# Operands of the small GpSimd instruction issued before each indirect gather and scatter in the expert phase

A Trainium2 kernel in raw Bass, reviewed for correctness before it was run.

## The reference

~~~python
import math
import jax, jax.numpy as jnp
from jax import lax
import numpy as np
D_MODEL = 1024
BATCH = 1
SEQ = 2048
DEPTH = 1
CHUNK = 64
N_META = 16
PREFIX_LEN = 128
HEAD_DIM = 64
A_HEADS = 8
A_KV_HEADS = 2
A_GROUP = A_HEADS // A_KV_HEADS
WINDOW = 128
WINDOW_CHUNKS = WINDOW // CHUNK
B_HEADS = 8
Q_BLOCK = 128
D_MIX = (A_HEADS + B_HEADS) * HEAD_DIM
N_BUCKETS = 32
MAX_DISTANCE = 128
N_GROUPS = 4
EXPERTS_PER_GROUP = 8
N_EXPERTS = N_GROUPS * EXPERTS_PER_GROUP
TOP_K_IN_GROUP = 2
D_EXPERT = 512
MOE_BLOCK = 128
LN_EPS = 1e-5
DN_ALPHA = (2 * DEPTH) ** 0.25
DN_BETA = (8 * DEPTH) ** -0.25
N_IN = 2 * A_HEADS * 0 + A_HEADS * HEAD_DIM + 2 * A_KV_HEADS * HEAD_DIM + 3 * B_HEADS * HEAD_DIM + B_HEADS
kernel_name = "hybrid_swa_sink_fox_hmoe_block"
def layer_norm(x, g, b):
    xf = x.astype(jnp.float32)
    mu = jnp.mean(xf, -1, keepdims=True)
    var = jnp.mean(jnp.square(xf - mu), -1, keepdims=True)
    y = (xf - mu) * lax.rsqrt(var + LN_EPS)
    return (y * g.astype(jnp.float32) + b.astype(jnp.float32)).astype(x.dtype)
def t5_bucket(rel):
    half = N_BUCKETS // 2
    max_exact = half // 2
    n = jnp.abs(rel)
    nf = jnp.maximum(n, 1).astype(jnp.float32)
    large = max_exact + (jnp.log(nf / max_exact) / math.log(MAX_DISTANCE / max_exact)
                         * (half - max_exact)).astype(jnp.int32)
    large = jnp.minimum(large, half - 1)
    return jnp.where(rel > 0, half, 0) + jnp.where(n < max_exact, n, large)
def chunk_band(t):
    lead, ncp = t.shape[0], t.shape[1]
    meta = jnp.broadcast_to(t[:, :1, :N_META], (lead, ncp, N_META) + t.shape[3:])
    segs = [meta]
    for j in range(WINDOW_CHUNKS - 1, 0, -1):
        segs.append(jnp.concatenate([jnp.zeros_like(t[:, :j]), t[:, :-j]], axis=1))
    segs.append(t)
    return jnp.concatenate(segs, axis=2)
def to_padded(t):
    filler = jnp.zeros((t.shape[0], PREFIX_LEN - N_META) + t.shape[2:], t.dtype)
    return jnp.concatenate([t[:, :N_META], filler, t[:, N_META:]], axis=1)
def from_padded(t):
    return jnp.concatenate([t[:, :N_META], t[:, PREFIX_LEN:]], axis=1)
def sliding_sink_attention(q, k, v, sinks, rel_bias, pos, key_real):
    b, lp, _ = q.shape
    ncp = lp // CHUNK
    qc = q.reshape(b, ncp, CHUNK, A_KV_HEADS, A_GROUP, HEAD_DIM)
    kb = chunk_band(k.reshape(b, ncp, CHUNK, A_KV_HEADS, HEAD_DIM))
    vb = chunk_band(v.reshape(b, ncp, CHUNK, A_KV_HEADS, HEAD_DIM))
    kbl = kb.shape[2]
    s = jnp.einsum('bcqhgd,bckhd->bchgqk', qc, kb).astype(jnp.float32) * (HEAD_DIM ** -0.5)
    qpos = pos.reshape(ncp, CHUNK)
    kpos = chunk_band(qpos[None])[0]
    bucket = t5_bucket(kpos[:, None, :] - qpos[:, :, None])
    bias = rel_bias.astype(jnp.float32)[bucket]
    bias = bias.reshape(ncp, CHUNK, kbl, A_KV_HEADS, A_GROUP).transpose(0, 3, 4, 1, 2)
    kmask = chunk_band(key_real.reshape(1, ncp, CHUNK))[0].at[:, :N_META].set(True)
    s = jnp.where(kmask[None, :, None, None, None, :], s + bias[None], -jnp.inf)
    sink = jnp.broadcast_to(sinks.astype(jnp.float32).reshape(1, 1, A_KV_HEADS, A_GROUP, 1, 1),
                            s.shape[:-1] + (1,))
    p = jax.nn.softmax(jnp.concatenate([s, sink], axis=-1), axis=-1)[..., :-1]
    o = jnp.einsum('bchgqk,bckhd->bcqhgd', p.astype(v.dtype), vb)
    return o.reshape(b, lp, A_HEADS * HEAD_DIM)
def forgetting_attention(q, k, v, log_f, key_valid):
    b, lp, _ = q.shape
    q = q.reshape(b, lp, B_HEADS, HEAD_DIM)
    k = k.reshape(b, lp, B_HEADS, HEAD_DIM)
    v = v.reshape(b, lp, B_HEADS, HEAD_DIM)
    cum = jnp.swapaxes(jnp.cumsum(log_f, axis=1), 1, 2)
    idx = jnp.arange(lp)
    outs = []
    for i in range(lp // Q_BLOCK):
        lo, hi = i * Q_BLOCK, (i + 1) * Q_BLOCK
        s = jnp.einsum('bqhd,bkhd->bhqk', q[:, lo:hi], k[:, :hi]).astype(jnp.float32) * (HEAD_DIM ** -0.5)
        s = s + cum[:, :, lo:hi, None] - cum[:, :, None, :hi]
        mask = (idx[None, :hi] <= idx[lo:hi, None]) & key_valid[None, :hi]
        p = jax.nn.softmax(jnp.where(mask, s, -jnp.inf), axis=-1)
        outs.append(jnp.einsum('bhqk,bkhd->bqhd', p.astype(v.dtype), v[:, :hi]))
    return jnp.concatenate(outs, axis=1).reshape(b, lp, B_HEADS * HEAD_DIM)
def hierarchical_moe(h, w_rg, b_rg, w_re, b_re, w_e_gate, w_e_up, w_e_down):
    b, l, d = h.shape
    xt = h.reshape(-1, d)
    m = xt.shape[0]
    xf = xt.astype(jnp.float32)
    g_logits = xf @ w_rg.astype(jnp.float32) + b_rg.astype(jnp.float32)
    g_prob = jax.nn.softmax(g_logits, axis=-1)
    g_idx = jnp.argmax(g_logits, axis=-1)
    g_w = jnp.take_along_axis(g_prob, g_idx[:, None], axis=1)
    e_logits = (xf @ w_re.astype(jnp.float32) + b_re.astype(jnp.float32)).reshape(m, N_GROUPS, EXPERTS_PER_GROUP)
    e_sel = jnp.take_along_axis(e_logits, g_idx[:, None, None], axis=1)[:, 0]
    top_v, top_i = lax.top_k(e_sel, TOP_K_IN_GROUP)
    gate = jax.nn.softmax(top_v, axis=-1) * g_w
    expert = g_idx[:, None].astype(jnp.int32) * EXPERTS_PER_GROUP + top_i.astype(jnp.int32)
    n_assign = m * TOP_K_IN_GROUP
    flat_e = expert.reshape(-1)
    flat_tok = jnp.repeat(jnp.arange(m, dtype=jnp.int32), TOP_K_IN_GROUP)
    flat_g = gate.reshape(-1).astype(h.dtype)
    order = jnp.argsort(flat_e)
    se = flat_e[order]
    counts = jnp.bincount(flat_e, length=N_EXPERTS)
    padded = (counts + MOE_BLOCK - 1) // MOE_BLOCK * MOE_BLOCK
    start = jnp.cumsum(counts) - counts
    pend = jnp.cumsum(padded)
    pstart = pend - padded
    dest = pstart[se] + jnp.arange(n_assign, dtype=jnp.int32) - start[se]
    nb = (n_assign + N_EXPERTS * (MOE_BLOCK - 1) + MOE_BLOCK - 1) // MOE_BLOCK
    prows = nb * MOE_BLOCK
    row_tok = jnp.zeros((prows,), jnp.int32).at[dest].set(flat_tok[order])
    row_g = jnp.zeros((prows,), h.dtype).at[dest].set(flat_g[order])
    blk_e = jnp.minimum(jnp.searchsorted(pend, jnp.arange(nb, dtype=jnp.int32) * MOE_BLOCK, side='right'),
                        N_EXPERTS - 1)
    xs = xt[row_tok].reshape(nb, MOE_BLOCK, d)
    def expert_block(args):
        xb, e = args
        hid = jax.nn.silu(xb @ w_e_gate[e]) * (xb @ w_e_up[e])
        return hid @ w_e_down[e]
    ys = lax.map(expert_block, (xs, blk_e))
    y = jnp.zeros_like(xt).at[row_tok].add(ys.reshape(prows, d) * row_g[:, None])
    return y.reshape(b, l, d)
def setup_inputs(seed: int = 0) -> dict:
    key = jax.random.key(seed)
    ks = jax.random.split(key, 24)
    f32 = jnp.float32
    def nrm(k, shape, scale):
        return jax.random.normal(k, shape, f32) * scale
    return {
        'x': nrm(ks[0], (BATCH, SEQ, D_MODEL), 1.0),
        'meta': nrm(ks[1], (N_META, D_MODEL), 1.0),
        'ln_in_g': 1.0 + nrm(ks[2], (D_MODEL,), 0.02),
        'ln_in_b': nrm(ks[3], (D_MODEL,), 0.02),
        'rel_bias': nrm(ks[4], (N_BUCKETS, A_HEADS), 0.5),
        'w_in': nrm(ks[5], (DEPTH, D_MODEL, N_IN), D_MODEL ** -0.5),
        'b_f': jnp.linspace(1.0, 6.0, B_HEADS, dtype=f32)[None, :] + nrm(ks[6], (DEPTH, B_HEADS), 0.1),
        'sinks': nrm(ks[7], (DEPTH, A_HEADS), 0.5),
        'w_o': nrm(ks[8], (DEPTH, D_MIX, D_MODEL), D_MIX ** -0.5 * DN_BETA),
        'ln1_g': 1.0 + nrm(ks[9], (DEPTH, D_MODEL), 0.02),
        'ln1_b': nrm(ks[10], (DEPTH, D_MODEL), 0.02),
        'w_rg': nrm(ks[11], (DEPTH, D_MODEL, N_GROUPS), D_MODEL ** -0.5),
        'b_rg': nrm(ks[12], (DEPTH, N_GROUPS), 0.01),
        'w_re': nrm(ks[13], (DEPTH, D_MODEL, N_EXPERTS), D_MODEL ** -0.5),
        'b_re': nrm(ks[14], (DEPTH, N_EXPERTS), 0.01),
        'w_e_gate': nrm(ks[15], (DEPTH, N_EXPERTS, D_MODEL, D_EXPERT), D_MODEL ** -0.5),
        'w_e_up': nrm(ks[16], (DEPTH, N_EXPERTS, D_MODEL, D_EXPERT), D_MODEL ** -0.5),
        'w_e_down': nrm(ks[17], (DEPTH, N_EXPERTS, D_EXPERT, D_MODEL), D_EXPERT ** -0.5 * DN_BETA),
        'ln2_g': 1.0 + nrm(ks[18], (DEPTH, D_MODEL), 0.02),
        'ln2_b': nrm(ks[19], (DEPTH, D_MODEL), 0.02),
    }
def reference(x, meta, ln_in_g, ln_in_b, rel_bias, w_in, b_f, sinks, w_o, ln1_g, ln1_b,
              w_rg, b_rg, w_re, b_re, w_e_gate, w_e_up, w_e_down, ln2_g, ln2_b):
    b, s, d = x.shape
    h = jnp.concatenate([jnp.broadcast_to(meta.astype(x.dtype)[None], (b, N_META, d)), x], axis=1)
    h = layer_norm(h, ln_in_g, ln_in_b)
    lp = PREFIX_LEN + s
    idx = jnp.arange(lp, dtype=jnp.int32)
    is_meta = idx < N_META
    is_real = idx >= PREFIX_LEN
    key_valid = is_meta | is_real
    pos = jnp.where(is_real, idx - (PREFIX_LEN - N_META), jnp.where(is_meta, idx, 0))
    sizes = [A_HEADS * HEAD_DIM, A_KV_HEADS * HEAD_DIM, A_KV_HEADS * HEAD_DIM,
             B_HEADS * HEAD_DIM, B_HEADS * HEAD_DIM, B_HEADS * HEAD_DIM, B_HEADS]
    splits = [int(c) for c in np.cumsum(sizes)[:-1]]
    for l in range(DEPTH):
        proj = h @ w_in[l]
        qa, ka, va, qb, kb, vb, fb = jnp.split(proj, splits, axis=-1)
        log_f = jax.nn.log_sigmoid(fb.astype(jnp.float32) + b_f[l].astype(jnp.float32))
        o_a = sliding_sink_attention(to_padded(qa), to_padded(ka), to_padded(va),
                                     sinks[l], rel_bias, pos, is_real)
        o_b = forgetting_attention(to_padded(qb), to_padded(kb), to_padded(vb),
                                   to_padded(log_f), key_valid)
        mix = from_padded(jnp.concatenate([o_a, o_b], axis=-1)) @ w_o[l]
        h = layer_norm(DN_ALPHA * h + mix, ln1_g[l], ln1_b[l])
        ffn = hierarchical_moe(h, w_rg[l], b_rg[l], w_re[l], b_re[l],
                               w_e_gate[l], w_e_up[l], w_e_down[l])
        h = layer_norm(DN_ALPHA * h + ffn, ln2_g[l], ln2_b[l])
    return h[:, N_META:]
_drawn_inputs = setup_inputs
def setup_inputs(seed=0):
    import zlib
    import numpy as np
    out = dict(_drawn_inputs(seed))
    spreads = {}
    factors = {'meta': 8.022,
     'sinks': 64.0,
     'b_rg': 7.108,
     'b_re': 19.711,
     'ln2_g': 8.469,
     'ln2_b': 8.271}
    for name, (base, spread) in spreads.items():
        noise = np.random.default_rng([zlib.crc32(name.encode()), seed]).standard_normal(out[name].shape)
        drawn = base * np.exp(spread * noise) if base else spread * noise
        out[name] = __import__('jax').numpy.asarray(drawn.astype(out[name].dtype))
    for name, factor in factors.items():
        out[name] = (out[name] * factor).astype(out[name].dtype)
    return out
~~~

## The kernel before

This version failed with a data race:

~~~text
RaceCondition: Single-core race (core 0)
READ(moe_tick) without proper synchronization with prior op WRITE(moe_tick) which is Pool instruction #225, but this READ is only synchronized with Pool instructions through #224.
Prior Instruction I-17131 :  PL TensorTensor wait:S[moe_indexed]>=1 out=[dt.float32@moe_tick_set:[[1, 1], [1, 1]]] in=[dt.float32@moe_tick_set:[[1, 1], [1, 1]], dt.float32@moe_tick_set:[[1, 1], [1, 1]]] op=AluOpType.add 
Current Instruction I-17136 :  PL TensorTensor wait:S[moe_indexed]>=2 out=[dt.float32@moe_tick_set:[[1, 1], [1, 1]]] in=[dt.float32@moe_tick_set:[[1, 1], [1, 1]], dt.float32@moe_tick_set:[[1, 1], [1, 1]]] op=AluOpType.add 
~~~

Parts that the change does not touch are left out, as marked.

~~~python
from contextlib import ExitStack
import concourse.bass as bass
from concourse import mybir
ALU = mybir.AluOpType
ACT = mybir.ActivationFunctionType
AX = mybir.AxisListType
F32 = mybir.dt.float32
F32R = mybir.dt.float32r
I32 = mybir.dt.int32
U32 = mybir.dt.uint32
P = 128
D = 1024
KT = D // P
SEQ = 2048
META = 16
TOK = SEQ + META
TILES = SEQ // P
HD = 64
A_HEADS = 8
A_KV = 2
B_HEADS = 8
HEADS = A_HEADS + B_HEADS
CHUNK = 64
N_BUCKETS = 32
MAX_DISTANCE = 128
N_IN = (A_HEADS + 2 * A_KV + 3 * B_HEADS) * HD + B_HEADS
SCALE = HD ** -0.5
EPS = 1e-5
ALPHA = 2 ** 0.25
N_GROUPS = 4
PER_GROUP = 8
N_EXPERTS = N_GROUPS * PER_GROUP
D_EXPERT = 512
NEG = -1e30
SBT = 512
SBS = SEQ // SBT
CHUNKS = (N_IN - B_HEADS) // P
Q_CHUNKS = [0, 1, 2, 3, 6, 7, 8, 9]
K_CHUNKS = [4, 10, 11, 12, 13]
V_CHUNKS = [5, 14, 15, 16, 17]
QK_CHUNKS = sorted(Q_CHUNKS + K_CHUNKS)
GROUP_CHUNKS = 3
GROUPS = CHUNKS // GROUP_CHUNKS
# ... lines 44 to 47 left out
class Space:
    def __init__(self, nc, ctx, phase, sems):
        self.nc, self.ctx, self.phase, self.sems = nc, ctx, phase, sems
        self.cleared = []
        ctx.callback(self.clear)
    def sb(self, name, shape, dt=F32):
        return self.ctx.enter_context(self.nc.sbuf_tensor(f"{self.phase}_{name}", shape, dt))
    def ps(self, name, shape, dt=F32):
        return self.ctx.enter_context(self.nc.psum_tensor(f"{self.phase}_{name}", shape, dt))
    def sem(self, name):
        self.cleared.append(self.nc.alloc_semaphore(name=f"{self.phase}_{name}"))
        return self.cleared[-1]
    def clear(self):
        if self.cleared:
            self.nc.clear_and_free_semaphores(self.cleared)
            self.nc.all_engine_barrier()
    def pool_dma_sem(self, name):
        return self.sems.enter_context(self.nc.semaphore(f"{self.phase}_{name}"))
def row_broadcast(ap, parts):
    return bass.AP(ap.tensor, ap.offset, [[0, parts]] + [list(x) for x in ap.ap])
def phase_project(nc, sems, ident, t, gates):
    with ExitStack() as ctx:
# ... lines 70 to 84 left out
        GW = GROUP_CHUNKS * P
# ... lines 86 to 131 left out
        CPS = CHUNKS + 1
# ... lines 133 to 138 left out
        META_TILE = (0, 0, 0)
# ... lines 140 to 145 left out
        def _(sp):
# ... lines 147 to 152 left out
            def load_w(sb, g):
                G = GROUPS * sb + g
# ... lines 155 to 227 left out
        def _(act):
            def weights_high(sb, g):
                G = GROUPS * sb + g
# ... lines 231 to 303 left out
        def _(dve):
            def weights_low(sb, g):
                G = GROUPS * sb + g
# ... lines 307 to 447 left out
def phase_window(nc, sems, ident, t, gates):
    with ExitStack() as ctx:
        m = Space(nc, ctx, "win", sems)
        PREV = META + CHUNK
        SPAN = PREV + P
        R0 = SPAN - META + CHUNK - 65
        TAB = 320
        assert R0 == 191
        PAD = CHUNK - META
# ... lines 457 to 465 left out
        far = m.sb("far", [P, A_HEADS])
        tick = m.sb("tick", [1, 8])
        sink = m.sb("sink", [P, A_HEADS])
        bias = m.sb("bias", [P, A_HEADS, SPAN])
# ... lines 470 to 649 left out
        def _(dve):
# ... lines 651 to 671 left out
            def add_bias(n, slot, use, half):
                add = bias0 if is_tile(n, 0) else bias
                heads = slice(4 * half, 4 * half + 4)
                for h in range(4 * half, 4 * half + 4):
                    if h == 0:
                        wait(dve, p_turned, 4 * (n - 1))
                    if h % 2 == 0:
                        dve.wait_ge(s_done, 4 * n + h // 2 + 1)
                        nc.vector.memset(tick[:, 4 * slot + h // 2:4 * slot + h // 2 + 1], 0.0)
                    nc.vector.tensor_tensor_reduce(out=s[:, slot, h], in0=ps_s[h // 2][:, h % 2, 0:SPAN], in1=add[:, h],
                                                   scale=1.0, scalar=sink[:, h:h + 1], op0=ALU.add, op1=ALU.max,
# ... lines 683 to 817 left out
def phase_forget(nc, sems, ident, t):
    with ExitStack() as ctx:
# ... lines 820 to 822 left out
        PAIRS = B_HEADS // 2
        DIAG = P + META
        S_BANKS, T_BANKS = 3, 3
        P_SLOTS = 4
        SLOTS = 4
        PRODUCTS, COPY, BACK = 2, 3, 4
        MASK = -2.0 ** 100
        SPLIT_STEP = TILES2 // 4
# ... lines 831 to 846 left out
        s = m.sb("s", [P, SLOTS, TOK])
        tick = m.sb("tick", [1, 8 * SLOTS])
        mx = m.sb("mx", [P, SLOTS, 8])
        ntop = m.sb("ntop", [P, SLOTS])
# ... lines 851 to 910 left out
        PIECES = pieces_before[-1]
# ... lines 912 to 1023 left out
        def _(dve):
            def add_bias(pair, n, number, key, width):
# ... lines 1026 to 1035 left out
                dve.wait_ge(s_done, CHS * pair + number + 1)
                nc.vector.memset(tick[:, 8 * slot + c:8 * slot + c + 1], 0.0)
                nc.vector.tensor_tensor_reduce(out=s[:, slot, key:key + width], in0=ps_s[number % S_BANKS][:, 0:width],
                                               in1=ncum[:, u, key:key + width], scale=1.0, scalar=10 * MASK,
# ... lines 1040 to 1148 left out
def phase_mix(nc, sems, ident, t, logits):
    with ExitStack() as ctx:
        m = Space(nc, ctx, "mix", sems)
        NR = N_GROUPS + N_EXPERTS
# ... lines 1153 to 1355 left out
ROWS = 64
NOBODY = 4 * SEQ
LEAST_PAIRS = 2 * SEQ // P // 2
def phase_route(nc, sems, ident, t, logits, route):
    with ExitStack() as ctx:
        m = Space(nc, ctx, "route", sems)
        T, G, E, X = TILES, N_GROUPS, PER_GROUP, N_EXPERTS
# ... lines 1363 to 1378 left out
        cand = m.sb("cand", [P, T, X])
        first = m.sb("first", [P, T])
        top = [m.sb(f"top{i}", [P, T]) for i in range(2)]
        pick = [m.sb(f"pick{i}", [P, T, X]) for i in range(2)]
        both = m.sb("both", [P, T, X])
        ratio = m.sb("ratio", [P, T])
        den = m.sb("den", [P, T])
        base = m.sb("base", [P, T + 1, X])
        count_i = m.sb("count_i", [P, X], I32)
        blocks = m.sb("blocks", [P, X])
        ends = m.sb("ends", [P, X])
        place = m.sb("place", [P, T, X])
        row_f = m.sb("row_f", [P, T])
        passed = m.sb("passed", [1, ROWS, X])
        expert_f = m.sb("expert_f", [1, ROWS])
        pairs_i = m.sb("pairs_i", [1, 1], I32)
        rows_tok = m.sb("rows_tok", [ROWS, P])
        one_x = m.sb("one_x", [P, X])
        ps_rank = m.ps("ps_rank", [P, T, X])
        ps_count = m.ps("ps_count", [P, T, X])
        ps_tok = m.ps("ps_tok", [P, 512])
        consts = m.sem("consts")
        step = m.sem("step")
        exped = m.sem("exped")
        to_exp = m.sem("to_exp")
        counted = m.sem("counted")
        cleared = m.sem("cleared")
        scattered = m.pool_dma_sem("scattered")
        rows_ready = m.sem("rows_ready")
        tok_in = m.sem("tok_in")
        tok_turned = m.sem("tok_turned")
        both_ready = m.sem("both_ready")
        block = ctx.enter_context(nc.Block())
        @block.sync
        def _(sp):
            sp.wait_ge(consts, 10)
            sp.dma_start(t["row_token"].rearrange("(b p) a -> b (p a)", p=P), nobody[:]).then_inc(cleared, 16)
            sp.wait_ge(scattered, 16 * 2 * T)
            sp.dma_start(rows_tok[:], t["row_token"].rearrange("(b p) a -> b (p a)", p=P)).then_inc(tok_in, 16)
        @block.gpsimd
        def _(pool):
            made = [0]
            def constant(instruction):
                made[0] += 1
                instruction.then_inc(consts, 1)
                pool.wait_ge(consts, made[0])
            constant(nc.gpsimd.iota(left_g[:], [[-1, G]], base=G, channel_multiplier=0,
                                    allow_small_or_imprecise_dtypes=True))
            constant(nc.gpsimd.iota(left_x[:], [[-1, X]], base=X, channel_multiplier=0,
                                    allow_small_or_imprecise_dtypes=True))
            constant(nc.gpsimd.iota(token[:], [[P, T]], base=0, channel_multiplier=1,
                                    allow_small_or_imprecise_dtypes=True))
            constant(nc.gpsimd.iota(second[:], [[P, T]], base=SEQ, channel_multiplier=1,
                                    allow_small_or_imprecise_dtypes=True))
            constant(nc.gpsimd.iota(block_no[:], [[1, ROWS]], base=0, channel_multiplier=0,
                                    allow_small_or_imprecise_dtypes=True))
            constant(nc.gpsimd.memset(ones[:], 1.0))
            constant(nc.gpsimd.affine_select(out=before[:], in_=ones[:], compare_op=ALU.is_gt, fill=0.0, base=0,
                                             pattern=[[1, P]], channel_multiplier=-1))
            constant(nc.gpsimd.memset(one_x[:], 1.0))
            constant(nc.gpsimd.memset(base[:, 0, :], 0.0))
            constant(nc.gpsimd.memset(nobody[:], float(NOBODY)))
            pool.wait_ge(cleared, 16)
            for i in range(2):
                pool.wait_ge(rows_ready, i + 1)
                for n in range(T):
                    pool.indirect_dma_start(out=t["row_token"], out_offset=bass.IndirectOffsetOnAxis(
                        ap=route["row"][i][:, n:n + 1], axis=0), in_=(token, second)[i][:, n:n + 1], in_offset=None
                    ).then_inc(scattered, 16)
            pool.wait_ge(scattered, 16 * 2 * T)
        @block.scalar
        def _(act):
            act.wait_ge(to_exp, 1)
            nc.scalar.activation(gexp[:], gcand[:], ACT.Exp).then_inc(exped, 1)
            act.wait_ge(to_exp, 2)
            nc.scalar.activation(ratio[:], den[:], ACT.Exp).then_inc(exped, 1)
        @block.vector
        def _(dve):
            steps = [0]
            def then(instruction):
                steps[0] += 1
                instruction.then_inc(step, 1)
                dve.wait_ge(step, steps[0])
            v = nc.vector
            gl, xl = logits[:, :, 0:G], logits[:, :, G:]
            def wide(ap, n):
                return ap.unsqueeze(2).to_broadcast([P, T, n])
            def row(ap, n):
                return ap.unsqueeze(1).to_broadcast([P, T, n])
            dve.wait_ge(consts, 10)
            then(v.tensor_reduce(gmax[:], gl, AX.X, ALU.max))
            then(v.tensor_tensor(gcand[:], gl, wide(gmax[:], G), ALU.is_equal))
            then(v.tensor_tensor(gcand[:], gcand[:], row(left_g[:], G), ALU.mult))
            then(v.tensor_reduce(gfirst[:], gcand[:], AX.X, ALU.max))
            then(v.tensor_tensor(group[:], gcand[:], wide(gfirst[:], G), ALU.is_equal))
            v.tensor_tensor(gcand[:], gl, wide(gmax[:], G), ALU.subtract).then_inc(to_exp, 1)
            dve.wait_ge(exped, 1)
            then(v.tensor_reduce(gweight[:], gexp[:], AX.X, ALU.add))
            then(v.reciprocal(gweight[:], gweight[:]))
            then(v.tensor_scalar(hide[:], group[:], 1.0, -NEG, ALU.subtract, ALU.mult))
            for g in range(G):
                cols = slice(g * E, (g + 1) * E)
                v.tensor_tensor(el[:, :, cols], xl[:, :, cols], group[:, :, g:g + 1].to_broadcast([P, T, E]), ALU.mult)
            then(v.memset(first[:], 0.0))
            for g in range(G):
                cols = slice(g * E, (g + 1) * E)
                last = v.tensor_tensor(el[:, :, cols], el[:, :, cols], hide[:, :, g:g + 1].to_broadcast([P, T, E]), ALU.add)
            then(last)
            for i in range(2):
                then(v.tensor_reduce(top[i][:], el[:], AX.X, ALU.max))
                then(v.tensor_tensor(cand[:], el[:], wide(top[i][:], X), ALU.is_equal))
                then(v.tensor_tensor(cand[:], cand[:], row(left_x[:], X), ALU.mult))
                then(v.tensor_reduce(first[:], cand[:], AX.X, ALU.max))
                then(v.tensor_tensor(pick[i][:], cand[:], wide(first[:], X), ALU.is_equal))
                if i == 0:
                    then(v.scalar_tensor_tensor(out=el[:], in0=pick[0][:], scalar=10 * NEG, in1=el[:],
                                                op0=ALU.mult, op1=ALU.add))
            v.tensor_tensor(both[:], pick[0][:], pick[1][:], ALU.add).then_inc(both_ready, 1)
            v.tensor_tensor(den[:], top[1][:], top[0][:], ALU.subtract).then_inc(to_exp, 1)
            dve.wait_ge(exped, 2)
            then(v.tensor_scalar(den[:], ratio[:], 1.0, None, ALU.add))
            then(v.reciprocal(den[:], den[:]))
            then(v.tensor_tensor(route["gate"][0][:], den[:], gweight[:], ALU.mult))
            then(v.tensor_tensor(route["gate"][1][:], route["gate"][0][:], ratio[:], ALU.mult))
            dve.wait_ge(counted, 1)
            for n in range(T):
                then(v.tensor_tensor(base[:, n + 1], base[:, n], ps_count[:, n], ALU.add))
            then(v.tensor_scalar(count_i[:], base[:, T], float(P - 1), None, ALU.add))
            then(v.tensor_scalar(count_i[:], count_i[:], P.bit_length() - 1, None, ALU.arith_shift_right))
            then(v.tensor_copy(blocks[:], count_i[:]))
            then(v.tensor_tensor_scan(ends[:], one_x[:], blocks[:], 0.0, ALU.mult, ALU.add))
            then(v.tensor_tensor(blocks[:], ends[:], blocks[:], ALU.subtract))
            then(v.tensor_scalar(blocks[:], blocks[:], float(P), None, ALU.mult))
            then(v.tensor_tensor(place[:], base[:, 0:T], ps_rank[:], ALU.add))
            then(v.tensor_tensor(place[:], place[:], row(blocks[:], X), ALU.add))
            for i in range(2):
                then(v.tensor_tensor(cand[:], place[:], pick[i][:], ALU.mult))
                then(v.tensor_reduce(row_f[:], cand[:], AX.X, ALU.add))
                v.tensor_copy(route["row"][i][:], row_f[:]).then_inc(rows_ready, 1)
            then(v.tensor_tensor(passed[:], ends[0:1].unsqueeze(1).to_broadcast([1, ROWS, X]),
                                 block_no[:].unsqueeze(2).to_broadcast([1, ROWS, X]), ALU.is_le))
            then(v.tensor_reduce(expert_f[:], passed[:], AX.X, ALU.add))
            then(v.tensor_scalar(expert_f[:], expert_f[:], float(X - 1), None, ALU.min))
            v.tensor_copy(route["expert"][:, 0:ROWS], expert_f[:])
            v.memset(route["expert"][:, ROWS:], 0)
            v.memset(route["fresh"][:, ROWS:], 0)
            v.memset(route["tokens"][:, ROWS:], float(NOBODY))
            v.memset(route["codes"][:, ROWS:], float(NOBODY))
            v.memset(route["fresh"][:, 0:1], 1)
            then(v.tensor_tensor(route["fresh"][:, 1:ROWS], expert_f[:, 1:ROWS], expert_f[:, 0:ROWS - 1], ALU.not_equal))
            then(v.tensor_scalar(pairs_i[:], ends[0:1, X - 1:X], float(1 - 2 * LEAST_PAIRS), None, ALU.add))
            then(v.tensor_scalar(route["more_pairs"][:], pairs_i[:], 1, None, ALU.arith_shift_right))
            dve.wait_ge(tok_turned, 1)
            codes = route["codes"][:, 0:ROWS]
            then(v.tensor_copy(codes, ps_tok[:, 0:ROWS]))
            then(v.tensor_scalar(route["tokens"][:, 0:ROWS], codes, float(SEQ), float(-SEQ), ALU.is_ge, ALU.mult))
            then(v.tensor_tensor(route["tokens"][:, 0:ROWS], route["tokens"][:, 0:ROWS], codes, ALU.add))
        @block.tensor
        def _(pe):
            pe.wait_ge(consts, 10)
            pe.wait_ge(both_ready, 1)
            flat = both[:].rearrange("p t x -> p (t x)")
            nc.tensor.matmul(ps_rank[:].rearrange("p t x -> p (t x)"), before[:], flat, start=True, stop=True)
            nc.tensor.matmul(ps_count[:].rearrange("p t x -> p (t x)"), ones[:], flat, start=True,
                             stop=True).then_inc(counted, 1)
            pe.wait_ge(tok_in, 16)
            nc.tensor.transpose(ps_tok[:, 0:ROWS], rows_tok[:], ident[0:ROWS, 0:ROWS]).then_inc(tok_turned, 1)
def phase_experts(nc, sems, ident, t, route):
    with ExitStack() as ctx:
        m = Space(nc, ctx, "moe", sems)
        DT = D_EXPERT // P
        w_raw = m.sb("w_raw", [P, KT, 2, D_EXPERT])
        d_raw = m.sb("d_raw", [P, DT, D])
        w_hi = m.sb("w_hi", [P, KT, 2 * D_EXPERT], F32R)
        w_lo = m.sb("w_lo", [P, KT, 2 * D_EXPERT], F32R)
        d_hi = m.sb("d_hi", [P, DT, D], F32R)
        d_lo = m.sb("d_lo", [P, DT, D], F32R)
        index = [m.sb(f"index{i}", [P, 1], I32) for i in range(2)]
        code = [m.sb(f"code{i}", [P, 1], I32) for i in range(2)]
        tick = m.sb("tick", [1, 1])
        x = m.sb("x", [P, 2, D])
        xT_hi = m.sb("xT_hi", [P, 2, KT, P], F32R)
        xT_lo = m.sb("xT_lo", [P, 2, KT, P], F32R)
        sig = m.sb("sig", [P, D_EXPERT])
        act_g = m.sb("act_g", [P, D_EXPERT])
        hid = m.sb("hid", [P, D_EXPERT])
        hT_hi = m.sb("hT_hi", [P, DT, P], F32R)
        hT_lo = m.sb("hT_lo", [P, DT, P], F32R)
        y = m.sb("y", [P, 2, D])
        ps_gu = m.ps("ps_gu", [P, 2, D_EXPERT])
        ps_y = m.ps("ps_y", [P, D])
        ps_x = m.ps("ps_x", [P, KT, P])
        ps_h = m.ps("ps_h", [P, DT, P])
        gu_in = [m.sem(f"gu_in{i}") for i in range(2)]
        dn_in = [m.sem(f"dn_in{i}") for i in range(2)]
        gu_high = m.sem("gu_high")
        gu_split = m.sem("gu_split")
        dn_high = m.sem("dn_high")
        dn_split = m.sem("dn_split")
        cleared = m.sem("cleared")
        indexed = m.sem("indexed")
        coded = m.sem("coded")
        x_in = [m.pool_dma_sem(f"x_in{i}") for i in range(2)]
        x_turned = m.sem("x_turned")
        xT_high = m.sem("xT_high")
        xT_split = m.sem("xT_split")
        gu_used = m.sem("gu_used")
        dn_used = m.sem("dn_used")
        sigmoid = m.sem("sigmoid")
        silu = m.sem("silu")
        hidden = m.sem("hidden")
        h_turned = m.sem("h_turned")
        hT_high = m.sem("hT_high")
        hT_split = m.sem("hT_split")
        y_copied = m.sem("y_copied")
        y_stored = [m.pool_dma_sem(f"y_stored{i}") for i in range(2)]
        block = ctx.enter_context(nc.Block())
        EARLY = 6
        def block_pairs(engine, body):
            more = engine.value_load(route["more_pairs"][0:1, 0:1], min_val=0, max_val=ROWS // 2 - LEAST_PAIRS)
            pairs = engine.snap(more + LEAST_PAIRS)
            body(0, 0, 0)
            body(1, 1, 0)
            body(2, 0, 1)
            body(3, 1, 1)
            with engine.Fori(2, pairs) as pair:
                body(2 * pair, 0, pair)
                body(2 * pair + 1, 1, pair)
            return pairs
        def is_block(b, number):
            return isinstance(b, int) and b == number
        def before(b, slot, use):
            return b - 1, 1 - slot, use if slot else use - 1
        def after(b, slot, use):
            return b + 1, 1 - slot, use + 1 if slot else use
        @block.sync
        def _(sp):
            def look_up(b):
                return (sp.value_load(route["expert"][0:1, bass.ds(b, 1)], min_val=0, max_val=N_EXPERTS - 1),
                        sp.value_load(route["fresh"][0:1, bass.ds(b, 1)], min_val=0, max_val=1))
            def fetch_gate_up(b):
                expert, fresh = look_up(b)
                for half in range(2):
                    ks = slice(half * KT // 2, (half + 1) * KT // 2)
                    wait(sp, gu_split, KT * (b - 1) + KT // 2 * (half + 1))
                    for j, name in enumerate(("w_e_gate", "w_e_up")):
                        src = t[name][0, bass.ds(expert, 1)].squeeze(0).rearrange("(k p) n -> p k n", p=P)
                        sp.dma_start(w_raw[:, ks, j], src[:, ks], cond=fresh).then_inc(gu_in[half], 16)
            def fetch_down(b):
                expert, fresh = look_up(b)
                wait(sp, dn_split, DT * b)
                for half in range(2):
                    ks = slice(half * DT // 2, (half + 1) * DT // 2)
                    src = t["w_e_down"][0, bass.ds(expert, 1)].squeeze(0).rearrange("(k p) n -> p k n", p=P)
                    sp.dma_start(d_raw[:, ks], src[:, ks], cond=fresh).then_inc(dn_in[half], 16)
            fetch_gate_up(0)
            fetch_down(0)
            fetch_gate_up(1)
            def body(b, slot, use):
                if not is_block(b, 0):
                    fetch_down(b)
                fetch_gate_up(b + 2)
            block_pairs(sp, body)
        @block.gpsimd
        def _(pool):
            def touch():
                nc.gpsimd.tensor_tensor(tick[:], tick[:], tick[:], ALU.add)
            def gather(b, slot, use):
                pool.wait_ge(indexed, b + 1)
                wait(pool, x_turned, b - 1)
                touch()
                pool.indirect_dma_start(out=x[:, slot], out_offset=None, in_=t["h1"],
                                        in_offset=bass.IndirectOffsetOnAxis(ap=index[slot][:], axis=0),
                                        bounds_check=SEQ - 1, oob_is_err=False).then_inc(x_in[slot], 16)
            def scatter(b, slot):
                pool.wait_ge(coded, b + 1)
                pool.wait_ge(y_copied, b + 1)
                touch()
                pool.indirect_dma_start(out=t["y"], in_=y[:, slot], in_offset=None,
                                        out_offset=bass.IndirectOffsetOnAxis(ap=code[slot][:], axis=0),
                                        bounds_check=2 * SEQ - 1, oob_is_err=False).then_inc(y_stored[slot], 16)
            nc.gpsimd.memset(tick[:], 0.0).then_inc(cleared, 1)
            nc.gpsimd.memset(x[:], 0.0).then_inc(cleared, 1)
            pool.wait_ge(cleared, 2)
            gather(0, 0, 0)
            gather(1, 1, 0)
            def body(b, slot, use):
                if not (is_block(b, 0) or is_block(b, 1)):
                    scatter(b - 2, slot)
                if not is_block(b, 0):
                    gather(*after(b, slot, use))
            pairs = block_pairs(pool, body)
            scatter(2 * pairs - 2, 0)
            scatter(2 * pairs - 1, 1)
            for i in range(2):
                pool.wait_ge(x_in[i], 16 * (pairs + 1 - i))
                pool.wait_ge(gu_in[i], 32 * (2 * pairs + 2))
                pool.wait_ge(dn_in[i], 16 * (2 * pairs))
                pool.wait_ge(y_stored[i], 16 * pairs)
        @block.scalar
        def _(act):
            def gu_highs(b, ks):
                for k in ks:
                    if k % (KT // 2) == 0:
                        act.wait_ge(gu_in[k // (KT // 2)], 32 * (b + 1))
                    wait(act, gu_used, KT * (b - 1) + k + 1)
                    nc.scalar.activation(w_hi[:, k], w_raw[:, k].rearrange("p j n -> p (j n)"),
                                         ACT.Copy).then_inc(gu_high, 1)
            def dn_highs(b):
                for k in range(DT):
                    if k % (DT // 2) == 0:
                        act.wait_ge(dn_in[k // (DT // 2)], 16 * (b + 1))
                    wait(act, dn_used, DT * (b - 1) + k + 1)
                    nc.scalar.activation(d_hi[:, k], d_raw[:, k], ACT.Copy).then_inc(dn_high, 1)
            def x_high(b, slot):
                act.wait_ge(x_turned, b + 1)
                wait(act, gu_used, KT * (b - 1))
                nc.scalar.activation(xT_hi[:, slot], ps_x[:], ACT.Copy).then_inc(xT_high, 1)
            def swish(b):
                act.wait_ge(gu_used, KT * (b + 1))
                wait(act, silu, b)
                nc.scalar.activation(sig[:], ps_gu[:, 0], ACT.Sigmoid).then_inc(sigmoid, 1)
            def hidden_high(b):
                act.wait_ge(h_turned, b + 1)
                wait(act, dn_used, DT * b)
                nc.scalar.activation(hT_hi[:], ps_h[:], ACT.Copy).then_inc(hT_high, 1)
            def output(b, slot, use):
                act.wait_ge(dn_used, DT * (b + 1))
                wait(act, y_stored[slot], 16 * use)
                nc.scalar.activation(y[:, slot], ps_y[:], ACT.Copy).then_inc(y_copied, 1)
            x_high(0, 0)
            gu_highs(0, range(KT))
            def body(b, slot, use):
                if not is_block(b, 0):
                    if not is_block(b, 1):
                        output(b - 2, slot, use - 1)
                    hidden_high(b - 1)
                    dn_highs(b - 1)
                gu_highs(b + 1, range(0, EARLY))
                swish(b)
                x_high(b + 1, 1 - slot)
                gu_highs(b + 1, range(EARLY, KT))
            pairs = block_pairs(act, body)
            output(2 * pairs - 2, 0, pairs - 1)
            hidden_high(2 * pairs - 1)
            dn_highs(2 * pairs - 1)
            output(2 * pairs - 1, 1, pairs - 1)
        @block.vector
        def _(dve):
            def pick_index(b, slot, use):
                wait(dve, x_in[slot], 16 * use)
                nc.vector.tensor_scalar(index[slot][:], route["tokens"][:, bass.ds(b, 1)], 0.0, None,
                                        ALU.add).then_inc(indexed, 1)
            def pick_code(b, slot, use):
                wait(dve, y_stored[slot], 16 * use)
                nc.vector.tensor_scalar(code[slot][:], route["codes"][:, bass.ds(b, 1)], 0.0, None,
                                        ALU.add).then_inc(coded, 1)
            def gu_lows(b, ks):
                for k in ks:
                    dve.wait_ge(gu_high, KT * b + k + 1)
                    nc.vector.tensor_tensor(w_lo[:, k], w_raw[:, k].rearrange("p j n -> p (j n)"),
                                            w_hi[:, k].bitcast(F32), ALU.subtract).then_inc(gu_split, 1)
            def dn_lows(b):
                for k in range(DT):
                    dve.wait_ge(dn_high, DT * b + k + 1)
                    nc.vector.tensor_tensor(d_lo[:, k], d_raw[:, k], d_hi[:, k].bitcast(F32),
                                            ALU.subtract).then_inc(dn_split, 1)
            def x_low(b, slot):
                dve.wait_ge(xT_high, b + 1)
                nc.vector.tensor_tensor(xT_lo[:, slot], ps_x[:], xT_hi[:, slot].bitcast(F32), ALU.subtract).then_inc(xT_split, 1)
            def swish(b):
                dve.wait_ge(sigmoid, b + 1)
                nc.vector.tensor_tensor(act_g[:], ps_gu[:, 0], sig[:], ALU.mult).then_inc(silu, 1)
                dve.wait_ge(silu, b + 1)
                wait(dve, h_turned, b)
                nc.vector.tensor_tensor(hid[:], act_g[:], ps_gu[:, 1], ALU.mult).then_inc(hidden, 1)
            def hidden_low(b):
                dve.wait_ge(hT_high, b + 1)
                nc.vector.tensor_tensor(hT_lo[:], ps_h[:], hT_hi[:].bitcast(F32), ALU.subtract).then_inc(hT_split, 1)
            def body(b, slot, use):
                if not is_block(b, 0):
                    pick_index(*after(b, slot, use))
                    hidden_low(b - 1)
                    dn_lows(b - 1)
                    pick_code(*before(b, slot, use))
                gu_lows(b + 1, range(0, EARLY))
                swish(b)
                x_low(b + 1, 1 - slot)
                gu_lows(b + 1, range(EARLY, KT))
            pick_index(0, 0, 0)
            pick_index(1, 1, 0)
            x_low(0, 0)
            gu_lows(0, range(KT))
            pairs = block_pairs(dve, body)
            pick_code(2 * pairs - 1, 1, pairs - 1)
            hidden_low(2 * pairs - 1)
            dn_lows(2 * pairs - 1)
        @block.tensor
        def _(pe):
            def gate_up(b, slot):
                pe.wait_ge(xT_split, b + 1)
                wait(pe, hidden, b)
                for k in range(KT):
                    pe.wait_ge(gu_split, KT * b + k + 1)
                    for j in range(2):
                        out, cols = ps_gu[:, j], slice(j * D_EXPERT, (j + 1) * D_EXPERT)
                        nc.tensor.matmul(out, xT_hi[:, slot, k], w_hi[:, k, cols], start=k == 0, stop=False)
                        nc.tensor.matmul(out, xT_hi[:, slot, k], w_lo[:, k, cols], start=False, stop=False)
                        done = nc.tensor.matmul(out, xT_lo[:, slot, k], w_hi[:, k, cols],
                                                start=False, stop=k == KT - 1)
                    done.then_inc(gu_used, 1)
            def down(b):
                pe.wait_ge(hT_split, b + 1)
                wait(pe, y_copied, b)
                for k in range(DT):
                    pe.wait_ge(dn_split, DT * b + k + 1)
                    for j in range(D // 512):
                        out, cols = ps_y[:, j * 512:(j + 1) * 512], slice(j * 512, (j + 1) * 512)
                        nc.tensor.matmul(out, hT_hi[:, k], d_hi[:, k, cols], start=k == 0, stop=False)
                        nc.tensor.matmul(out, hT_hi[:, k], d_lo[:, k, cols], start=False, stop=False)
                        done = nc.tensor.matmul(out, hT_lo[:, k], d_hi[:, k, cols], start=False, stop=k == DT - 1)
                    done.then_inc(dn_used, 1)
            def turn_x(b, slot, use):
                pe.wait_ge(x_in[slot], 16 * (use + 1))
                wait(pe, xT_split, b)
                for k in range(KT):
                    done = nc.tensor.transpose(ps_x[:, k], x[:, slot, k * P:(k + 1) * P], ident[:])
                done.then_inc(x_turned, 1)
            def turn_hidden(b):
                pe.wait_ge(hidden, b + 1)
                wait(pe, hT_split, b)
                for k in range(DT):
                    done = nc.tensor.transpose(ps_h[:, k], hid[:, k * P:(k + 1) * P], ident[:])
                done.then_inc(h_turned, 1)
            turn_x(0, 0, 0)
            def body(b, slot, use):
                gate_up(b, slot)
                turn_x(*after(b, slot, use))
                if not is_block(b, 0):
                    down(b - 1)
                turn_hidden(b)
            pairs = block_pairs(pe, body)
            down(2 * pairs - 1)
def phase_combine(nc, sems, t, route):
    with ExitStack() as ctx:
        m = Space(nc, ctx, "out", sems)
        gain = m.sb("gain", [P, D])
        shift = m.sb("shift", [P, D])
        eps = m.sb("eps", [P, 1])
        h1 = m.sb("h1", [P, 2, D])
        y0 = m.sb("y0", [P, 2, D])
        y1 = m.sb("y1", [P, 2, D])
        base = m.sb("base", [P, 2, D])
        junk = m.sb("junk", [P, D])
        out = m.sb("out", [P, 2, D])
        nmean = m.sb("nmean", [P, 2])
        ssq = m.sb("ssq", [P, 2])
        std = m.sb("std", [P, 2])
        rstd = m.sb("rstd", [P, 2])
        const_in = m.sem("const_in")
        eps_ready = m.sem("eps_ready")
        h1_in = [m.sem(f"h1_in{i}") for i in range(2)]
# ... lines 1841 to 1932 left out
def hybrid_block_kernel(nc, t):
    with ExitStack() as ctx:
        for name, shape in (("h", (SEQ, D)), ("qT", (HEADS * HD, SEQ)), ("kT", ((A_KV + B_HEADS) * HD, TOK)),
# ... lines 1936 to 1938 left out
            t[name] = nc.dram_tensor(name, shape, F32, kind="Internal").ap()
        ident = ctx.enter_context(nc.sbuf_tensor("ident", [P, P], F32))
# ... lines 1941 to 1960 left out
_INS = ['x', 'meta', 'ln_in_g', 'ln_in_b', 'rel_bias', 'w_in', 'b_f', 'sinks', 'w_o', 'ln1_g', 'ln1_b',
        'w_rg', 'b_rg', 'w_re', 'b_re', 'w_e_gate', 'w_e_up', 'w_e_down', 'ln2_g', 'ln2_b']
def kernel(**inputs):
# ... lines 1964 to 1969 left out
    for name in _INS:
        a = _np.ascontiguousarray(inputs[name])
        arrays[f"in_{name}_dram"] = a
        t[name] = nc.dram_tensor(f"in_{name}_dram", a.shape, _mybir.dt.from_np(a.dtype), kind="ExternalInput").ap()
    t["out"] = nc.dram_tensor("out_0_dram", (1, SEQ, D), F32, kind="ExternalOutput").ap()
# ... lines 1975 to 1978 left out
~~~

## The change

In the expert phase, the GpSimd queue issues a one-element add, `touch()`, after its semaphore waits and before each indirect DMA, so that an ordinary engine instruction takes the wait. That add used to read and write the same cell, which made each call depend on the previous one. The new version reads a separate cell, `still`, cleared once at the start and never written again. `tick` becomes a write-only destination, so no `touch()` reads what an earlier one wrote.

~~~diff
--- before.py
+++ after.py
@@ -1555,8 +1555,9 @@
         d_lo = m.sb("d_lo", [P, DT, D], F32R)
         index = [m.sb(f"index{i}", [P, 1], I32) for i in range(2)]
         code = [m.sb(f"code{i}", [P, 1], I32) for i in range(2)]
         tick = m.sb("tick", [1, 1])
+        still = m.sb("still", [1, 1])
         x = m.sb("x", [P, 2, D])
         xT_hi = m.sb("xT_hi", [P, 2, KT, P], F32R)
         xT_lo = m.sb("xT_lo", [P, 2, KT, P], F32R)
         sig = m.sb("sig", [P, D_EXPERT])
@@ -1641,9 +1642,9 @@
             block_pairs(sp, body)
         @block.gpsimd
         def _(pool):
             def touch():
-                nc.gpsimd.tensor_tensor(tick[:], tick[:], tick[:], ALU.add)
+                nc.gpsimd.tensor_tensor(tick[:], still[:], still[:], ALU.add)
             def gather(b, slot, use):
                 pool.wait_ge(indexed, b + 1)
                 wait(pool, x_turned, b - 1)
                 touch()
@@ -1656,9 +1657,9 @@
                 touch()
                 pool.indirect_dma_start(out=t["y"], in_=y[:, slot], in_offset=None,
                                         out_offset=bass.IndirectOffsetOnAxis(ap=code[slot][:], axis=0),
                                         bounds_check=2 * SEQ - 1, oob_is_err=False).then_inc(y_stored[slot], 16)
-            nc.gpsimd.memset(tick[:], 0.0).then_inc(cleared, 1)
+            nc.gpsimd.memset(still[:], 0.0).then_inc(cleared, 1)
             nc.gpsimd.memset(x[:], 0.0).then_inc(cleared, 1)
             pool.wait_ge(cleared, 2)
             gather(0, 0, 0)
             gather(1, 1, 0)
~~~

## The check

The check is the build for the chip, then a run in the instruction-level simulator with its race detector on. The run must end, and the outputs must be finite and agree with the reference within bounds. The ways it can end:

A. it passes
B. a data race: two accesses to the same memory (SBUF, PSUM or DRAM) that nothing orders, a PSUM bank conflict among them
C. a semaphore race: a wait that different increments can meet, or an increment or clear that is not ordered with a wait and can change what the wait sees
D. deadlock or hang: instructions wait on each other for ever, whether the build finds the cycle, the simulator stops, or the run times out
E. NaN or inf turns up in an output or on the way
F. wrong values: finite, but they differ from the reference by more than the check allows
G. a read of memory that was never written or still holds another tile's data, or an access out of bounds
H. the build refuses the kernel: no space, an operand or instruction that the hardware rules do not allow, or a check of the builder such as low-precision accumulation
I. the chip stops the program with an error

## The review, before the run

**`still`.** Pool clears it with `nc.gpsimd.memset(still[:], 0.0).then_inc(cleared, 1)`. `x` is cleared next, and `pool.wait_ge(cleared, 2)` precedes the first `touch()`. Nothing writes `still` afterwards, so every read is initialised and ordered. The reported read-after-write is gone.

**`tick`, the place that deserves the least trust.** It is still one `[1, 1]` cell, and every `touch()` writes it. `touch()` carries no `then_inc`, so no increment of its own could show that an earlier one completed. Tracing the start:
- `cleared >= 2` covers Pool through the memset of `x`, which the old report numbers #224.
- `gather(0, 0, 0)` waits for `indexed >= 1`, and its `touch()` is #225.
- Its DMA increments `x_in[0]`, but Pool does not wait on `x_in` until the end of the phase.
- `gather(1, 1, 0)` waits only for `indexed >= 2`; the `x_turned` threshold is 0.
- `indexed` reaches 2 from `pick_index(1, 1, 0)`, whose `x_in[1]` threshold is 16*0. DVE therefore needs nothing from Pool's #225.

The second `touch()` is thus known to follow Pool only through #224, as in the old report. The pair I-17131 and I-17136 still conflicts on `moe_tick`, now as write after write. Later trips repeat this: `scatter(b - 2, slot)` and `gather(*after(b, slot, use))` each write the cell, with no wait on the earlier write.

Whether this fails depends on whether the detector accepts two writes by one engine in program order. The old report shows only that it does not accept a same-engine read after a write. On the chip the write order is harmless: the Trainium skill's GPSIMD Engine Reference gives each core its own partitions, so one core does both writes, and nobody reads the value.

Other phases suggest such writes are avoided. The DVE ticks use separate cells, `tick[:, 4 * slot + h // 2:...]` and `tick[:, 8 * slot + c:...]`, reused only after the slot turns over. That would be needless if repeated writes to one cell were accepted. The evidence is suggestive, not conclusive.

**`index` and `code`: safe.** DVE rewrites them after `x_in[slot] >= 16*use` and `y_stored[slot] >= 16*use`. Pool reads them after `indexed` and `coded` reach `b + 1`.

**`x`: safe.** Gather `b` waits for `x_turned >= b - 1`, so block `b - 2` has left that slot. The initial memset is covered by `cleared`.

**`y`: safe.** Scatter waits for `y_copied >= b + 1`. ACT refills a slot after `y_stored[slot] >= 16*use`.

**Closing counts: safe.** Gathers run from 0 to `2*pairs`, so slot 0 has `pairs + 1` and slot 1 has `pairs`, matching `16 * (pairs + 1 - i)`. Gate/up fetches number `2*pairs + 2`, each adding 32 per half. Down fetches number `2*pairs`, each adding 16 per half. Each slot has `pairs` scatters.

**`cleared`: safe.** There are still exactly two increments for the wait of 2.

**Deadlock: none introduced.** No wait was added or moved.

**Bounds: safe.** Empty rows give token 8192 - 2048 = 6144, above `SEQ - 1`. Their code, 8192, is above `2 * SEQ - 1`. Both are skipped under `oob_is_err=False`.

**Space and operands: safe.** The large SBUF tiles of this phase total about 186 KiB per partition, and `still` adds one element per row. The add takes three fp32 `[1, 1]` SBUF operands starting at partition 0.

**Numerics: unchanged.** `tick` never reaches an output. The stop at the second gather left the rest of the expert phase and the combine phase unexercised, so some risk remains there.

A: 0.38, B: 0.50, C: 0.02, D: 0.03, E: 0.01, F: 0.02, G: 0.02, H: 0.01, I: 0.01

Forecast: B.

## The result

The version failed with a data race.

~~~text
RaceCondition: Single-core race (core 0)
WRITE(moe_tick) without proper synchronization with prior op WRITE(moe_tick) which is Pool instruction #225, but this WRITE is only synchronized with Pool instructions through #224.
Prior Instruction I-17131 :  PL TensorTensor wait:S[moe_indexed]>=1 out=[dt.float32@moe_tick_set:[[1, 1], [1, 1]]] in=[dt.float32@moe_still_set:[[1, 1], [1, 1]], dt.float32@moe_still_set:[[1, 1], [1, 1]]] op=AluOpType.add 
Current Instruction I-17136 :  PL TensorTensor wait:S[moe_indexed]>=2 out=[dt.float32@moe_tick_set:[[1, 1], [1, 1]]] in=[dt.float32@moe_still_set:[[1, 1], [1, 1]], dt.float32@moe_still_set:[[1, 1], [1, 1]]] op=AluOpType.add 
~~~

## The repair

A later version passed the same check. Against the failing version:

~~~diff
--- before.py
+++ after.py
@@ -1549,19 +1549,19 @@
         DT = D_EXPERT // P
         w_raw = m.sb("w_raw", [P, KT, 2, D_EXPERT])
         d_raw = m.sb("d_raw", [P, DT, D])
         w_hi = m.sb("w_hi", [P, KT, 2 * D_EXPERT], F32R)
         w_lo = m.sb("w_lo", [P, KT, 2 * D_EXPERT], F32R)
         d_hi = m.sb("d_hi", [P, DT, D], F32R)
         d_lo = m.sb("d_lo", [P, DT, D], F32R)
         index = [m.sb(f"index{i}", [P, 1], I32) for i in range(2)]
         code = [m.sb(f"code{i}", [P, 1], I32) for i in range(2)]
-        tick = m.sb("tick", [1, 1])
+        tick = m.sb("tick", [1, 2])
         still = m.sb("still", [1, 1])
         x = m.sb("x", [P, 2, D])
         xT_hi = m.sb("xT_hi", [P, 2, KT, P], F32R)
         xT_lo = m.sb("xT_lo", [P, 2, KT, P], F32R)
         sig = m.sb("sig", [P, D_EXPERT])
         act_g = m.sb("act_g", [P, D_EXPERT])
         hid = m.sb("hid", [P, D_EXPERT])
         hT_hi = m.sb("hT_hi", [P, DT, P], F32R)
         hT_lo = m.sb("hT_lo", [P, DT, P], F32R)
@@ -1571,18 +1571,20 @@
         ps_x = m.ps("ps_x", [P, KT, P])
         ps_h = m.ps("ps_h", [P, DT, P])
         gu_in = [m.sem(f"gu_in{i}") for i in range(2)]
         dn_in = [m.sem(f"dn_in{i}") for i in range(2)]
         gu_high = m.sem("gu_high")
         gu_split = m.sem("gu_split")
         dn_high = m.sem("dn_high")
         dn_split = m.sem("dn_split")
         cleared = m.sem("cleared")
+        gathering = m.sem("gathering")
+        scattering = m.sem("scattering")
         indexed = m.sem("indexed")
         coded = m.sem("coded")
         x_in = [m.pool_dma_sem(f"x_in{i}") for i in range(2)]
         x_turned = m.sem("x_turned")
         xT_high = m.sem("xT_high")
         xT_split = m.sem("xT_split")
         gu_used = m.sem("gu_used")
         dn_used = m.sem("dn_used")
         sigmoid = m.sem("sigmoid")
@@ -1636,31 +1638,32 @@
             fetch_down(0)
             fetch_gate_up(1)
             def body(b, slot, use):
                 if not is_block(b, 0):
                     fetch_down(b)
                 fetch_gate_up(b + 2)
             block_pairs(sp, body)
         @block.gpsimd
         def _(pool):
-            def touch():
-                nc.gpsimd.tensor_tensor(tick[:], still[:], still[:], ALU.add)
+            def touch(which, sem, count):
+                wait(pool, sem, count)
+                nc.gpsimd.tensor_tensor(tick[:, which:which + 1], still[:], still[:], ALU.add).then_inc(sem, 1)
             def gather(b, slot, use):
                 pool.wait_ge(indexed, b + 1)
                 wait(pool, x_turned, b - 1)
-                touch()
+                touch(0, gathering, b)
                 pool.indirect_dma_start(out=x[:, slot], out_offset=None, in_=t["h1"],
                                         in_offset=bass.IndirectOffsetOnAxis(ap=index[slot][:], axis=0),
                                         bounds_check=SEQ - 1, oob_is_err=False).then_inc(x_in[slot], 16)
             def scatter(b, slot):
                 pool.wait_ge(coded, b + 1)
                 pool.wait_ge(y_copied, b + 1)
-                touch()
+                touch(1, scattering, b)
                 pool.indirect_dma_start(out=t["y"], in_=y[:, slot], in_offset=None,
                                         out_offset=bass.IndirectOffsetOnAxis(ap=code[slot][:], axis=0),
                                         bounds_check=2 * SEQ - 1, oob_is_err=False).then_inc(y_stored[slot], 16)
             nc.gpsimd.memset(still[:], 0.0).then_inc(cleared, 1)
             nc.gpsimd.memset(x[:], 0.0).then_inc(cleared, 1)
             pool.wait_ge(cleared, 2)
             gather(0, 0, 0)
             gather(1, 1, 0)
             def body(b, slot, use):
~~~

## Which parts matter

Each of these was run through the same check:

- only the part of the repair at lines 1558 to 1558 (from `tick = m.sb("tick", [1, 1])`) of the failing version: was refused by the build ("AssertionError: tensor_tensor free size mismatch: AP[0] has 2 elements per partition, AP[1] has 1 elements per partition /   line 1643, in phase_experts: @block.gpsimd /   line 1664, in _: gather(0, 0, 0)")
- only the part of the repair at lines 1580 to 1580 (from `indexed = m.sem("indexed")`) of the failing version: failed with a data race, as before
- the repair without its part at lines 1558 to 1558 (from `tick = m.sb("tick", [1, 1])`) of the failing version: was refused by the build ("IndexError: slice (Some(1), Some(2), None) for dimension 1 is out of range [0, 1] for [1, 1] /   line 1605, in block_pairs: body(2, 0, 1) /   line 1671, in body: scatter(b - 2, slot)")

## Why

The fault is in `touch()`. Its only instruction is `nc.gpsimd.tensor_tensor(tick[:], still[:], still[:], ALU.add)`. `tick` is `m.sb("tick", [1, 1])`, so every call writes the same cell. The instruction carries no `then_inc`, so no semaphore records that it has completed.

**How the message comes about.**
- Pool clears `still`, then `x`, and passes `pool.wait_ge(cleared, 2)`. That orders Pool through the memset of `x`, which fits "synchronized with Pool instructions through #224".
- `gather(0, 0, 0)` waits for `b + 1 = 1` on `indexed`. Its `touch()` is the prior instruction I-17131, which shows `moe_indexed]>=1` and is named as Pool #225.
- `gather(1, 1, 0)` waits for `indexed` to reach 2. Its `touch()` is the current instruction I-17136, which shows `moe_indexed]>=2`.
- The second increment of `indexed` comes from `pick_index(1, 1, 0)`, whose threshold on `x_in[1]` is 16 * 0. The `x_turned` threshold is `b - 1 = 0`. Neither needs anything from #225.

So the second write is known to follow Pool only through #224. The tool does not accept program order on the Pool queue as order between two writes of one cell.

The version before had the same gap. There each `touch()` read and wrote `tick`, and the tool reported the read. Moving the operands to `still` took the read away. The same two instructions still write `moe_tick`, so the message keeps its numbers; READ becomes WRITE, and the inputs shown become `moe_still_set`.

**What the repair does.** The lines that remove the race are in the third hunk. `touch(which, sem, count)` first runs `wait(pool, sem, count)`, and its add ends in `.then_inc(sem, 1)`. The calls are `touch(0, gathering, b)` and `touch(1, scattering, b)`. Gathers run in order from block 0, so exactly `b` increments of `gathering` come before gather `b`. Gather 1 therefore waits for 1, which only the add of gather 0 supplies. Scatters also run in order from block 0 to `2 * pairs - 1`, so the same count holds for `scattering`.

Each semaphore counts only its own kind, and the latest add of the other kind can come after the counted one, so with these two semaphores gather and scatter must not share a cell. That is the purpose of `tick = m.sb("tick", [1, 2])`. This is a true completion order, not a way round the check, although no output depends on the value.

**What the runs of parts decide.**
- The wider `tick` alone is refused by the build, because `tick[:]` then has two elements against one in `still`.
- The two semaphores alone fail with the same kind of race: declared but unused, they order nothing.
- The repair without the wider `tick` is refused when `scatter` first asks for `tick[:, 1:2]`, from `body(2, 0, 1)`.

The widening and the declarations therefore support the third hunk; they do not order anything themselves.

**What is not settled.** One cell with a single semaphore counting gathers and scatters together was not run. Two cells without waits was not run either, but it would leave gathers 0 and 1 on one cell. Whether `still` is needed once the waits exist was not run. The failing run names one pair only, so it does not show which later pairs the tool would also have reported.

## On a chip

Most likely only the checker objects: by the code, every `touch()` stores 0.0 + 0.0 into `tick`, and no line shown reads it, so neither order of the two writes can change a result. The Trainium skill's "GPSIMD Engine Reference" says that consecutive Pool instructions are no barrier between the cores, but `tick` lies in one partition and so belongs to one core. No run on a chip is shown.

## The review in hindsight

The review was right, though only by 0.50 against 0.38 for a pass. The deciding step was to trace the first two gathers by semaphore value instead of stopping at the removed read: "The second `touch()` is thus known to follow Pool only through #224". It found that the second increment of `indexed` needs nothing from #225, and it predicted the same pair, "now as write after write".

The remaining doubt was whether the tool accepts two writes by one engine in program order. The separate tick cells in the window and forget phases were fair indirect evidence, and the run settled the question for the Pool queue.

One sentence states more than the review traced, though nothing shown makes it wrong. "Later trips repeat this" says that there is no wait on the earlier write. Some pairs do have a chain of waits between them: `scatter(0, 0)` waits on `y_copied`, which follows `down(0)`, which PE issues after `turn_x(2, 0, 1)` has waited for gather 2's data. Whether that chain vouches for gather 2's `touch()`, which itself increments nothing, is not shown. The forecast did not depend on this.

## What to carry to other kernels

When a race report names a read, list every access that the two instructions make to that memory; removing the read leaves a write-after-write if both still write the cell. In this check, program order on the Pool queue orders neither a read nor a write after an earlier write, so for a scratch cell that Pool writes repeatedly, check that a semaphore wait or an explicit drain shows each write complete before the next. If separate semaphores order separate streams of writes, give each stream its own cell.
